# A change to a kernel

A Trainium2 kernel in raw Bass. Each change is traced through the code before it is run; then its result is given, and at the end why.

## The inputs

From the reference program:

~~~python
D_MODEL = 1024
BATCH = 1
SEQ = 256
DEPTH = 1
MIX_WIDTH = D_MODEL
POOL_WIDTH = MIX_WIDTH // 2
POOL_WINDOWS = (2, 4, 8, 16)
N_POOL_GROUPS = len(POOL_WINDOWS)
POOL_GROUP_WIDTH = POOL_WIDTH // N_POOL_GROUPS
ATTN_WIDTH = MIX_WIDTH - POOL_WIDTH
HEAD_DIM = 64
N_HEADS = ATTN_WIDTH // HEAD_DIM
IN_WIDTH = POOL_WIDTH + 3 * ATTN_WIDTH + N_HEADS
D_FF = 4 * D_MODEL
BLOCK_Q = 128
LN_EPS = 1e-5
NEG_INF = -1e30
ALPHA = float((2.0 * DEPTH) ** 0.25)
BETA = float((8.0 * DEPTH) ** -0.25)
DEPTH_2 = 2
N_MIXERS = 4
EPS = 1e-6
D_FF_2 = 2816
REL_BUCKETS = 32
REL_MAX_DIST = 2048
REL_HEADS = 8
A_HEADS = 8
A_HEAD_DIM = D_MODEL // A_HEADS
IDX_HEADS = 8
IDX_DIM = 64
TOPK_MAX = 256
Q_BLOCK = 128
A_SPLITS = (D_MODEL, 2 * D_MODEL, 3 * D_MODEL,
            3 * D_MODEL + IDX_HEADS * IDX_DIM,
            3 * D_MODEL + IDX_HEADS * IDX_DIM + IDX_DIM)
A_IN = 3 * D_MODEL + IDX_HEADS * IDX_DIM + IDX_DIM + IDX_HEADS
B_CHUNK = 128
B_HALF = 3 * D_MODEL
B_GROUPS = 8
def setup_inputs(seed=0):
    out = dict(first_inputs(seed))
    for name, value in second_inputs(seed + 1).items():
        if name != "x":
            out[name + "_2"] = value
    return out
def setup_inputs(seed=0):
    import zlib
    import numpy as np
    out = dict(_drawn_inputs(seed))
    spreads = {}
    factors = {'b_b_in_2': 3.995, 'b_ln_g_2': 3.398, 'b_ln_b_2': 8.0, 'b_b_sp_2': 3.303}
    for name, (base, spread) in spreads.items():
        noise = np.random.default_rng([zlib.crc32(name.encode()), seed]).standard_normal(out[name].shape)
        drawn = base * np.exp(spread * noise) if base else spread * noise
        out[name] = __import__('jax').numpy.asarray(drawn.astype(out[name].dtype))
    for name, factor in factors.items():
        out[name] = (out[name] * factor).astype(out[name].dtype)
    return out
~~~

## The kernel

This version passes the check below. Parts that the changes do not touch are left out, as marked.

~~~python
from collections import namedtuple
from contextlib import ExitStack
import numpy as np
import concourse.bass as bass
from concourse import mybir
F32 = mybir.dt.float32
F32R = mybir.dt.float32r
ACT = mybir.ActivationFunctionType
ALU = mybir.AluOpType
AX_X = mybir.AxisListType.X
P = 128
SEQ = 256
TT = SEQ // P
D = 1024
KD = D // P
N = 512
SLAB = 2048
RAW = 3
RING = 6
VW = 1024
VRING = 3
WIDTH = 512
HEADS = 8
DH1, DH2 = 64, 128
DI = 64
DFF1, DFF2, HALF_B = 4096, 2816, 3072
GROUP_B = HALF_B // 8
TOPK = 64
# ... lines 29 to 32 left out
BUCKETS, MAX_DIST = 32, 2048
DISTS = 384
# ... lines 35 to 38 left out
def column_slabs(w, cols):
    part = w[:, cols].reshape(2, 4, P, N)
# ... lines 41 to 43 left out
def wide_slab(w):
    out = np.zeros((KD, P, 256), w.dtype)
    out[:, :, :w.shape[1]] = w.reshape(KD, P, -1)
    return out.transpose(1, 0, 2).reshape(1, P, SLAB)
# ... lines 48 to 55 left out
class Splits:
    def __init__(self, one, total):
        self.next, self.one, self.total = 0, one, total
    def upto(self, end):
        while self.next < min(end, self.total):
            self.one(self.next)
            self.next += 1
def spread(ap, dims):
    return bass.AP(tensor=ap.tensor, offset=ap.offset, ap=[ap.ap[0]] + dims)
# ... lines 65 to 76 left out
def build(nc, dr):
    with ExitStack() as ctx:
        def sb(name, shape, dt=F32):
            return ctx.enter_context(nc.sbuf_tensor(name, shape, dt))
        def also(name, shape, words):
            return nc.alloc_sbuf_tensor_at(name, shape, F32, offset=nc.sbuf_base - 4 * words)
        def sem(name):
            return ctx.enter_context(nc.semaphore(name))
        def stage(name, signals, first=0, count=0):
            return namedtuple(name, "first end " + signals)(
                first, first + count, *[sem(f"{name}_{s}") for s in signals.split()])
# ... lines 88 to 94 left out
        hl = sb("hl", [P, 2, 2, N], F32R)
# ... lines 96 to 98 left out
        reg = sb("reg", [P, 7168])
        idr = sb("idr", [P, P], F32R)
        idf = sb("idf", [P, P])
        causal = sb("causal", [P, P])
        st = sb("st", [P, 192])
        acc = ctx.enter_context(nc.psum_tensor("acc", [P, 4, N], F32))
# ... lines 105 to 111 stand in the diff
        VB, WSP = 0, 6144
        raw_loaded = [sem(f"raw_loaded{i}") for i in range(RAW)]
        vec_loaded = [sem(f"vec_loaded{i}") for i in range(VRING)]
        hi_done, lo_done, slab_used = sem("hi_done"), sem("lo_done"), sem("slab_used")
        const_loaded, half_set, idr_ready = sem("const_loaded"), sem("half_set"), sem("idr_ready")
        small_loaded, bands_loaded, h_loaded = sem("small_loaded"), sem("bands_loaded"), sem("h_loaded")
        x_loaded, x_hi, x_lo = [sem("x_loaded0"), sem("x_loaded1")], sem("x_hi"), sem("x_lo")
        table_ready, table_copied = sem("table_ready"), sem("table_copied")
        table_stored, tables_stored = sem("table_stored"), sem("tables_stored")
        bias_loaded, wsp_loaded, wsp_masked = sem("bias_loaded"), sem("wsp_loaded"), sem("wsp_masked")
        vector_step, stored = sem("vector_step"), sem("stored")
        LAYER = "var_ready eps_added rstd_ready"
        FUSED = "unit_ready gate_ready hid_ready hl_hi hl_ready tp_ready ht_ready acc_ready"
        PROJ = "unit_ready evac"
        ATT = ("sc_ready bias_ready p_ready tp_ready pt_ready pv_ready att_ready "
# ... lines 127 to 130 left out
        def norm_stage(i, split_to=0):
            return Norm(TT * max(i - 1, 0), 2 * TT * i, split_to, *norm_sems)
        at = [0]
        def slabs(n):
# ... lines 135 to 141 stand in the diff
        l0 = stage("l0", LAYER)
        mlp = stage("mlp", FUSED, **slabs(4 * (DFF1 // 512)))
        l1 = stage("l1", LAYER)
        ffa = stage("ffa", FUSED, **slabs(3 * (DFF2 // 256)))
        a_in = stage("a_in", PROJ, **slabs(15))
        idx = stage("idx", "rel_ready relu_ready rel_used sel_ready")
        att2 = stage("att2", ATT)
        a_out = stage("a_out", "acc_ready", **slabs(4))
# ... lines 150 to 155 left out
        SLABS = at[0]
# ... lines 157 to 159 left out
        n0, n1, n2, n3, n4, n5, n6, n7 = (norm_stage(i, end) for i, end in enumerate(
            (f_mlp.start, f_ffa.start, ffa.end + RING, f_ffb.start, f_ffc.start, ffc.end + RING,
             f_ffd.start, 0)))
        def unit_list(stg, parts):
            out, m, ready = [], stg.first, 0
            for kind, dest, step, factor in parts:
                for i in range(1 if kind == "wide" else 2):
                    last = kind == "wide" or i == 1
                    ready += not last
                    out.append(Unit(
                        kind=kind, m=m, i=i, last=last, to=dest + i * step, factor=factor,
                        wait=(slab_used, m + (1 if kind == "wide" else 2)) if last
                        else (stg.unit_ready, ready)))
# ... lines 173 to 190 stand in the diff
        def half_of(head):
            return 64 * (head % 4 // 2), (2 * (head // 4) + head % 2) * SEQ
# ... lines 193 to 196 left out
        def key_blocks(g):
            return sum(t + 1 for t, _ in GROUPS[:g])
        def xn_tile(t):
            return hid[:, :] if t == 0 else hlf[:, 1, :]
        def acc_done(eng, src, t):
            if t == 0:
                eng.wait_ge(src.acc_ready, 1)
            else:
                eng.wait_ge(slab_used, src.end)
        def unit_done(eng, stg, f, c, t, i):
            if t == 0:
                eng.wait_ge(stg.unit_ready, c + 1 + i * f.period)
            else:
                eng.wait_ge(slab_used, f.up[c] + 2 + i * f.slabs)
# ... lines 211 to 324 left out
        def _(act):
# ... lines 326 to 330 left out
            splits = Splits(hi, SLABS)
# ... lines 332 to 350 left out
            def fused(stg, f, gate, width):
# ... lines 352 to 357 left out
                def turned(c, t, i):
                    for j in range(f.rows):
                        g = f.rows * (2 * c + t) + j
                        act.wait_ge(stg.tp_ready, g + 1 + i * 2 * f.rows * f.period)
                        nc.scalar.activation(ht[:, t, :, 2 * j:2 * j + 2, :],
                                             tp[:, g % 2, :].rearrange("p (i q n) -> p i q n", i=2, q=2),
                                             ACT.Copy).then_inc(stg.ht_ready, 1)
# ... lines 365 to 386 left out
            def silu_gate(stg, f, n):
                def gate(c, t, i):
                    unit_done(act, stg, f, c, t, i)
                    if c == 0:
                        act.wait_ge(n.rstd_ready, n.tiles + t + 1)
# ... lines 392 to 400 left out
                  .then_inc(mlp.gate_ready, 1)
            def gelu_gate(c, t, i):
# ... lines 403 to 409 stand in the diff
                        act.wait_ge(a.tp_ready, key_blocks(g))
# ... lines 411 to 421 stand in the diff
                        act.wait_ge(a.pv_ready, g)
                    for kb in range(GROUPS[g][0] + 1):
                        n = key_blocks(g) + kb
                        act.wait_ge(a.tp_ready, n + 1)
                        nc.scalar.activation(ptf[:, place_of(g) + kb * N:place_of(g) + (kb + 1) * N],
                                             tp[:, n % 2, :], ACT.Copy).then_inc(a.pt_ready, 1)
                def to_xt(t):
                    for j in range(tiles // 4):
                        tp_to_xt(a.xtp_ready, tiles // 4 * t + j, base + 4 * j, t, a.hi_ready)
                exps(0)
                exps(1)
                between()
                turned(0)
# ... lines 435 to 440 stand in the diff
                to_xt(1)
            for j in range(2):
                act.dma_start(hlf[:, j, :], dr["x_turned"][:, j, :]).then_inc(x_loaded[j], 16)
            for j in range(2):
                act.wait_ge(x_loaded[j], 16)
                nc.scalar.activation(xt[:, 0, 4 * j:4 * j + 4, :].rearrange("p k n -> p (k n)"),
                                     hlf[:, j, :], ACT.Copy).then_inc(x_hi, 1)
                splits.upto(j + 1)
# ... lines 449 to 456 stand in the diff
                    act.wait_ge(gates.abs_ready, 1)
# ... lines 458 to 471 stand in the diff
            fused(ffa, f_ffa, silu_gate(ffa, f_ffa, n1), 256)
            norm(n2, first=True)
            def relus(g):
# ... lines 475 to 477 left out
                keys = 4 * P * (GROUPS[g][0] + 1)
                nc.scalar.activation(by_head(hlf[:, g % 2, 0:keys]), scores_of(g), ACT.Relu, scale=DI ** -0.5)\
                  .then_inc(idx.relu_ready, 1)
            for n, u in enumerate(A_UNITS):
# ... lines 482 to 489 stand in the diff
            fused(ffc, f_ffc, silu_gate(ffc, f_ffc, n4), 256)
            norm(n5)
            for n, u in enumerate(B_UNITS):
                splits.upto(u.m + RING)
                v = reg[:, u.to:u.to + N]
                act.wait_ge(b_in.evac, n + 1)
# ... lines 496 to 502 left out
        def _(dve):
            steps = [0]
            def step(ins):
                steps[0] += 1
                ins.then_inc(vector_step, 1)
                dve.wait_ge(vector_step, steps[0])
            def lo(m, f=None, i=0):
                dve.wait_ge(hi_done, m + 1 + (i * f.slabs if f else 0))
                nc.vector.tensor_tensor(wlo[:, m % RING, :], raw[:, m % RAW, :], whi[:, m % RING, :],
                                        ALU.subtract).then_inc(lo_done, 1)
            splits = Splits(lo, SLABS)
            def half(t, j):
# ... lines 515 to 523 left out
            def layer(l, src, t, v, after=None):
# ... lines 525 to 539 left out
                for j in range(2):
                    ins = nc.vector.scalar_tensor_tensor(
# ... lines 542 to 556 left out
            def add_acc(n, src, t, factor, v=None):
# ... lines 558 to 560 left out
                for j in range(2):
                    ins = nc.vector.scalar_tensor_tensor(half(t, j), acc[:, 2 * t + j, :], factor, half(t, j),
# ... lines 563 to 619 left out
            def mixed_unit(c, t, i):
# ... lines 621 to 634 left out
                for g, a, b in mix_pieces(c):
                    y = hid[:, t * N + a:t * N + b]
                    ins = nc.vector.scalar_tensor_tensor(y, mm[:, 1, a:b], st[:, BSP + g:BSP + g + 1], y,
# ... lines 638 to 641 left out
            def normalize_v(c, t):
# ... lines 643 to 647 left out
                step(nc.vector.scalar_tensor_tensor(x, x, st[:, MV + 2 * t:MV + 2 * t + 1],
                                                    vec_of(v, N, (c % 2) * N), ALU.subtract, ALU.mult))
# ... lines 650 to 656 stand in the diff
                    s = scores_of(g)
                    post(g, s)
                    if g >= 2:
                        dve.wait_ge(a.p_ready, g - 1)
                    mx, neg = st[:, MX:MX + 4], st[:, NEG + 4 * (g % 2):NEG + 4 * (g % 2) + 4]
                    step(nc.vector.tensor_reduce(mx, s, AX_X, ALU.max))
                    if a is att1:
                        cq = st[:, CQ + 8 * t + 4 * hh:CQ + 8 * t + 4 * hh + 4]
                        step(nc.vector.tensor_tensor(mx, mx, cq, ALU.add))
                        nc.vector.tensor_tensor(neg, cq, mx, ALU.subtract).then_inc(a.bias_ready, 1)
                    else:
# ... lines 668 to 674 stand in the diff
                    hh = GROUPS[g][1]
                    nc.vector.tensor_tensor(by_head(att[:, hh * 4 * width:(hh + 1) * 4 * width]),
# ... lines 677 to 680 left out
                def turned(t):
                    for j in range(tiles // 4):
                        tp_to_xt(a.hi_ready, tiles // 4 * t + j, base + 4 * j, t, a.xt_ready)
# ... lines 684 to 694 stand in the diff
            def evacuate(stg, n, u):
                dve.wait_ge(*u.wait)
                if u.kind == "wide" and stg is w_in:
                    nc.vector.tensor_scalar(reg[0:HEADS, GZ:GZ + SEQ], mm[0:HEADS, n % 2, 0:SEQ],
                                            st[0:HEADS, BF:BF + 1], None, ALU.add).then_inc(gates.z_ready, 1)
                    return
                if u.kind == "wide":
                    nc.vector.tensor_copy(reg[:, KI:KI + SEQ], mm[:, n % 2, 0:SEQ])
                    nc.vector.tensor_scalar(st[:, WI:WI + 16], mm[:, n % 2, SEQ:SEQ + 16],
                                            HEADS ** -0.5, None, ALU.mult).then_inc(stg.evac, 1)
                    return
                to = hid[:, u.i * N:(u.i + 1) * N] if u.to < N and u.kind == "turned" and u is not None \
                    and stg is a_in and u.m == A_UNITS[QI_UNIT].m else reg[:, u.to:u.to + N]
                if u.factor is None:
                    ins = nc.vector.tensor_copy(to, mm[:, n % 2, :])
                else:
                    ins = nc.vector.tensor_scalar(to, mm[:, n % 2, :], u.factor, None, ALU.mult)
                ins.then_inc(stg.evac, 1)
            for j in range(2):
                k = slice(4 * j, 4 * j + 4)
                dve.wait_ge(x_hi, j + 1)
                nc.vector.tensor_tensor(xt[:, 1, k, :].rearrange("p k n -> p (k n)"), hlf[:, j, :],
                                        xt[:, 0, k, :].rearrange("p k n -> p (k n)"), ALU.subtract)\
                  .then_inc(x_lo, 1)
# ... lines 719 to 725 stand in the diff
                    z, e = reg[0:HEADS, GZ:GZ + SEQ], reg[0:HEADS, GE:GE + SEQ]
                    cf = reg[0:HEADS, CF:CF + SEQ]
                    dve.wait_ge(gates.ln_ready, 1)
                    step(nc.vector.scalar_tensor_tensor(z, z, 0.0, e, ALU.min, ALU.subtract))
                    step(nc.vector.tensor_tensor_scan(cf, reg[0:HEADS, ONES:ONES + SEQ], z, 0.0,
# ... lines 731 to 747 stand in the diff
                for p in range(2):
                    dve.wait_ge(pool.y_ready, p + 1)
# ... lines 750 to 754 left out
                          .then_inc(pool.y_scaled, 1)
                dve.wait_ge(pool.hi_ready, 1)
# ... lines 757 to 765 stand in the diff
                to_xt(n0, t)
            fused(mlp, f_mlp, squared_unit, N)
            for t in range(TT):
                layer(l1, mlp, t, 2).then_inc(n1.sum_ready, 1)
                dve.wait_ge(n1.sum_ready, n1.tiles + t + 1)
# ... lines 771 to 775 left out
            norm(n2, ffa, 0.5, 5, first=True)
# ... lines 777 to 783 stand in the diff
                    w = WI + 8 * t + 4 * hh + i
                    if hh == 0 and i == 0:
                        step(nc.vector.tensor_scalar(score, rel, st[:, w:w + 1], 0.0, ALU.mult, ALU.add))
                    elif i < 3:
                        step(nc.vector.scalar_tensor_tensor(score, rel, st[:, w:w + 1], score,
                                                            ALU.mult, ALU.add))
                    else:
# ... lines 791 to 812 stand in the diff
                keys = P * (t + 1)
                bias = htf[:, :].rearrange("p (i n) -> p i n", i=HEADS)[:, 4 * hh:4 * hh + 4, SEQ - keys:SEQ]
# ... lines 815 to 822 stand in the diff
            fused(ffc, f_ffc, gated_unit(ffc, f_ffc), 256)
# ... lines 824 to 829 left out
            for n, u in enumerate(B_UNITS):
# ... lines 831 to 833 left out
                if n < 2:
                    dve.wait_ge(n5.rstd_ready, n5.tiles + n + 1)
                nc.vector.scalar_tensor_tensor(reg[:, u.to:u.to + N], mm[:, n % 2, :],
                                               st[:, RSTD + u.i:RSTD + u.i + 1],
                                               vec_of(9 + n // 4, N, (n // 2 % 2) * N), ALU.mult, ALU.add)\
                  .then_inc(b_in.evac, 1)
# ... lines 840 to 853 left out
        def _(pe):
            def product(out, a, b, first, last):
                nc.tensor.matmul(out, a[0], b[0], start=first, stop=False)
                nc.tensor.matmul(out, a[0], b[1], start=False, stop=False)
                return nc.tensor.matmul(out, a[1], b[0], start=False, stop=last)
            def x_tile(k, t):
                return [xt[:, i, k, t * P:(t + 1) * P] for i in range(2)]
# ... lines 861 to 864 left out
            def row(m, k, half):
                return [w[:, m % RING, k * D + half * N:k * D + (half + 1) * N] for w in (whi, wlo)]
            def wide(m, k, start, n):
# ... lines 868 to 879 left out
            def project(stg, n, u, between=None):
                if n >= 2:
                    if stg is not w_in or n - 2 < GATE_UNIT:
                        pe.wait_ge(stg.evac, n - 1)
                    elif n - 2 == GATE_UNIT:
                        pe.wait_ge(gates.z_ready, 1)
                    else:
                        pe.wait_ge(stg.evac, n - 2)
                if u.kind == "tokens":
                    token_unit(n % 2, u.m, u.i, u.last, stg.unit_ready, between=between)
                elif u.kind == "turned":
                    for j in range(2):
                        for k in range(KD):
                            if k % 4 == 0:
                                pe.wait_ge(lo_done, u.m + k // 4 + 1)
# ... lines 895 to 897 left out
                            if u.last and j == 1 and k % 4 == 3:
                                ins.then_inc(slab_used, 1)
                    if not u.last:
                        ins.then_inc(stg.unit_ready, 1)
                else:
                    pe.wait_ge(lo_done, u.m + 1)
                    for k in range(KD):
                        ins = product(mm[:, n % 2, 0:SEQ], wide(u.m, k, 0, P), x_all(k), k == 0, k == KD - 1)
                    if stg is a_in:
                        for t in range(TT):
                            for k in range(KD):
# ... lines 909 to 931 stand in the diff
                    g = 2 * t + j
                    pe.wait_ge(n.xn_ready, n.halves + g + 1)
                    if g >= 2:
                        pe.wait_ge(n.xt_ready, n.halves + g - 1)
                    for k in range(4):
                        ins = nc.tensor.transpose(tp[:, g % 2, k * P:(k + 1) * P],
                                                  src[:, (4 * j + k) * P:(4 * j + k + 1) * P], idf[:, :])
                    ins.then_inc(n.tp_ready, 1)
            def fused(stg, f, norm, following=None, source=None, spatial=None, at=4):
# ... lines 941 to 987 left out
                if norm is not None:
                    if at == KD:
                        turn_tile()
                    pe.wait_ge(norm.xt_ready, norm.halves + 4)
# ... lines 992 to 1005 left out
                down(last, 0, 0)
# ... lines 1007 to 1024 stand in the diff
                        n = key_blocks(g) + kb
                        if n >= 2:
                            pe.wait_ge(a.pt_ready, n - 1)
                        for i in range(4):
                            p = place_of(g) + (i * (t + 1) + kb) * P
# ... lines 1030 to 1036 stand in the diff
                        for kb in range(t + 1):
                            p = place_of(g) + kb * N + i * P
                            ins = nc.tensor.matmul(mm[:, g % 2, i * width:(i + 1) * width], ptf[:, p:p + P],
                                                   value(kb, 4 * hh + i), start=kb == 0, stop=kb == t)
                    ins.then_inc(a.pv_ready, 1)
                def turn_att(t):
                    pe.wait_ge(a.att_ready, 2 * t + 2)
                    for j in range(tiles // 4):
                        g = tiles // 4 * t + j
                        if g >= 2:
                            pe.wait_ge(a.xt_ready, g - 1)
                        for k in range(4):
                            ins = nc.tensor.transpose(tp[:, g % 2, k * P:(k + 1) * P],
                                                      att[:, (4 * j + k) * P:(4 * j + k + 1) * P], idf[:, :])
                        ins.then_inc(a.xtp_ready, 1)
# ... lines 1052 to 1069 stand in the diff
                             reg[0:BUCKETS, BUCK:BUCK + DISTS], start=True, stop=True).then_inc(table_ready, 1)
            pe.wait_ge(gates.cf_ready, 1)
            pe.wait_ge(const_loaded, 32)
            for t in range(TT):
# ... lines 1074 to 1088 stand in the diff
                    return nc.tensor.matmul(out, reg[:, U1 + t * N + g * P:U1 + t * N + (g + 1) * P],
                                            band[:, b:b + P], start=first, stop=last)
# ... lines 1091 to 1097 left out
                for p in range(2):
                    pe.wait_ge(pool.d_copied, p + 1)
                    for q in range(2):
                        g = 2 * p + q
                        ins = nc.tensor.matmul(mm[:, p, q * SEQ:(q + 1) * SEQ],
                                               reg[:, POOLW + g * P:POOLW + (g + 1) * P],
                                               htf[:, g * SEQ:(g + 1) * SEQ], start=True, stop=True)
# ... lines 1105 to 1113 stand in the diff
            pe.wait_ge(n1.xt_ready, n1.halves + 2)
            fused(ffa, f_ffa, n1, at=KD)
            turn_norm(n2, 0)
            pe.wait_ge(n2.xt_ready, n2.halves + 2)
            def index_scores(g):
                t, hh = GROUPS[g]
                if g == 0:
                    pe.wait_ge(a_in.evac, QI_UNIT + 1)
                if g >= 2:
                    pe.wait_ge(idx.relu_ready, g - 1)
                keys = P * (t + 1)
                for i in range(4):
                    head = 4 * hh + i
                    r, c = half_of(head)
                    ins = nc.tensor.matmul(scores_of(g)[:, i, :],
# ... lines 1129 to 1149 stand in the diff
            fused(ffc, f_ffc, n4, lambda: turn_norm(n5, 0))
            pe.wait_ge(n5.xt_ready, n5.halves + 2)
            for n, u in enumerate(B_UNITS):
                project(b_in, n, u, (4, lambda: turn_norm(n5, 1)) if n == 0 else None)
                if n == 0:
                    pe.wait_ge(n5.xt_ready, n5.halves + 4)
            pe.wait_ge(b_in.evac, len(B_UNITS))
# ... lines 1157 to 1167 left out
            pe.wait_ge(n6.xt_ready, n6.halves + 2)
            fused(ffd, f_ffd, n6)
def mix_pieces(c):
    out, at = [], c * N
    while at < (c + 1) * N:
        g = at // GROUP_B
        end = min((g + 1) * GROUP_B, (c + 1) * N)
# ... lines 1175 to 1187 left out
def bucket_rows():
    d = np.maximum(SEQ - 1 - np.arange(DISTS), 0)
    half = BUCKETS // 2
# ... lines 1191 to 1193 left out
def kernel(**inputs):
# ... lines 1195 to 1197 left out
    x, w_in, w_mix = a["x"][0], a["w_in"][0], a["a_w_in_2"][0]
    q = WIDTH
    fout = 4 * WIDTH
    gate = np.zeros((D, P), w_in.dtype)
    gate[:, :HEADS] = w_in[:, fout:fout + HEADS]
    qi, ki = 3 * D, 3 * D + HEADS * DI
    key = w_mix[:, ki:ki + DI]
    index = np.concatenate([key, key, w_mix[:, ki + DI:ki + DI + HEADS]], 1)
# ... lines 1206 to 1210 left out
    def cols(w, start):
        return column_slabs(w, np.r_[start:start + N])
    def paired(w, start):
# ... lines 1214 to 1225 stand in the diff
           ffn(1, 1)])
    g2 = a["norm_g_2"]
# ... lines 1228 to 1231 left out
    for j in range(3):
        part = slice(j * D, (j + 1) * D)
# ... lines 1234 to 1262 left out
~~~

## The check

Each version is built for the chip and then run in the instruction-level simulator with its race detector on. The run must end, and the outputs must be finite and agree with the reference within bounds. A version can fail by a data race, a semaphore race, a deadlock, NaN or inf, wrong values, a read of memory that it has not written, or a refusal by the build. The simulator fills memory that was never written with NaN and refuses most reads of bytes that still belong to an earlier tile. The race detector takes semaphore waits and drains, with what follows from them, as order. Queue order serves between TensorE's matmuls and transposes, except in the row-tile case below; on another engine it does not order a compute instruction's write after an earlier compute instruction's read, whatever the distance. It also counts as data races, when nothing orders them, two engines on one PSUM bank and 32-partition quadrant, reads included; two matmuls from different row tiles of one tiling mode into one bank and quadrant; and two Pool instructions in which different Q7 cores both read or both write the same 16 partitions, the cores being counted from each operand's start partition. A wait on an engine's compute instruction covers its earlier compute instructions. Most reads of SBUF or PSUM bytes last written under another tensor's name are refused, padding included.

## Change 1, to the kernel above

~~~diff
--- before.py
+++ after.py
@@ -105,7 +105,7 @@
         mm = ctx.enter_context(nc.psum_tensor("mm", [P, 2, N], F32))
         tp = ctx.enter_context(nc.psum_tensor("tp", [P, 2, N], F32))
         SQ, RSTD, VAR, MV, BN, WI, BSP, PSC, BF, LRSTD = 0, 2, 4, 6, 10, 82, 98, 106, 110, 166
-        CQ, MX, NEG, RS, REC, HALF, TOP = 112, 128, 132, 140, 148, 152, 156
+        CQ, MX, NEG, RS, REC, HALF, TOP = 112, 128, 132, 168, 148, 152, 156
         U1, V1, QT1, KT1, CF, NCF, GZ, GE = 0, 1024, 2048, 3072, 4096, 4352, 4608, 4864
         POOLW, BUCK, TABLE, REL, ONES = 5120, 5632, 6016, 6400, 6656
         QT2, KT2, V2, KI, SCORE, SEL = 0, 2048, 4096, 6144, 6400, 6656
@@ -135,7 +135,7 @@
             at[0] += n
             return dict(first=at[0] - n, count=n)
         w_in = stage("w_in", PROJ, **slabs(9))
-        gates = stage("gates", "z_ready abs_ready exp_ready ln_ready cf_ready cq_ready cq_copied")
+        gates = stage("gates", "z_ready abs_ready exp_ready ln_ready cf_ready nc_hi nc_ready cq_ready")
         pool = stage("pool", "d_ready d_copied y_ready y_scaled hi_ready xt_ready")
         att1 = stage("att1", ATT)
         w_out = stage("w_out", "acc_ready", **slabs(4))
@@ -173,18 +173,20 @@
                 m += 1 if kind == "wide" else 2
             assert m == stg.end
             return out
-        IN_UNITS = unit_list(w_in, [("tokens", U1, N, None), ("wide", 0, 0, None), ("tokens", V1, N, None),
-                                    ("turned", QT1, N, DH1 ** -0.5), ("turned", KT1, N, None)])
+        IN_UNITS = unit_list(w_in, [("tokens", V1, N, None), ("wide", 0, 0, None), ("turned", QT1, N, DH1 ** -0.5),
+                                    ("turned", KT1, N, None), ("tokens", U1, N, None)])
         A_UNITS = unit_list(a_in, [("tokens", V2, D, None), ("wide", 0, 0, None), ("turned", -1, N, None),
-                                   ("tokens", V2 + N, D, None),
                                    ("turned", QT2, N, None), ("turned", QT2 + D, N, None),
-                                   ("turned", KT2, N, None), ("turned", KT2 + D, N, None)])
+                                   ("turned", KT2, N, None), ("turned", KT2 + D, N, None),
+                                   ("tokens", V2 + N, D, None)])
         B_UNITS = unit_list(b_in, [("tokens", VB + c * N, HALF_B, None) for c in range(HALF_B // N)])
         GATE_UNIT = 2
         QI_UNIT = 4
-        INDEX_AFTER = {6: 0, 8: 1, 10: 2, 12: 3}
+        INDEX_AFTER = {4: 0, 5: 1, 8: 2, 9: 3}
+        SELECT_AFTER = {6: (0, 0), 7: (0, 1), 10: (1, 0), 11: (1, 1)}
         GROUPS = [(t, hh) for t in range(TT) for hh in range(2)]
         ptf, att = hlf[:, 0, :], hlf[:, 1, :]
+        nc_hi, nc_lo = hl[0:HEADS, 1, 1, 0:SEQ], hl[0:HEADS, 1, 1, SEQ:2 * SEQ]
         def scores_of(g):
             pair = acc[:, 2 * (g % 2):2 * (g % 2) + 2, :].rearrange("p b (i n) -> p (b i) n", i=2)
             return pair[:, :, 0:P * (GROUPS[g][0] + 1)]
@@ -403,7 +405,7 @@
                 act.wait_ge(mixb.unit_taken, 2 * c + t + 1 + i * 2 * f_mix.period)
                 nc.scalar.activation(hid[:, t * N:(t + 1) * N], hid[:, t * N:(t + 1) * N],
                                      ACT.Gelu_apprx_tanh).then_inc(mixb.gate_ready, 1)
-            def attention(a, tiles, base, between):
+            def attention(a, tiles, base, end, between):
                 def exps(g):
                     act.wait_ge(a.bias_ready, g + 1)
                     if g >= 2:
@@ -411,11 +413,11 @@
                     keys = P * (GROUPS[g][0] + 1)
                     s = scores_of(g)
                     for i in range(4):
-                        r = 4 * (g % 2) + i
+                        n, r = NEG + 4 * (g % 2) + i, RS + 4 * g + i
                         ins = nc.scalar.activation(
                             hid[:, place_of(g) + i * keys:place_of(g) + (i + 1) * keys],
-                            s[:, i, :], ACT.Exp, bias=st[:, NEG + r:NEG + r + 1],
-                            accum_out=st[:, RS + r:RS + r + 1])
+                            s[:, i, :], ACT.Exp, bias=st[:, n:n + 1],
+                            accum_out=st[:, r:r + 1])
                     ins.then_inc(a.p_ready, 1)
                 def turned(g):
                     if g >= 2:
@@ -435,6 +437,7 @@
                 turned(1)
                 exps(2)
                 to_xt(0)
+                splits.upto(end)
                 turned(2)
                 exps(3)
                 turned(3)
@@ -449,8 +452,8 @@
             splits.upto(4)
             act.wait_ge(const_loaded, 32)
             nc.scalar.activation(idr[:, :], idf[:, :], ACT.Copy).then_inc(idr_ready, 1)
-            for u in IN_UNITS:
-                if u is IN_UNITS[GATE_UNIT + 2]:
+            for n, u in enumerate(IN_UNITS):
+                if n == GATE_UNIT + 2:
                     z, e = reg[0:HEADS, GZ:GZ + SEQ], reg[0:HEADS, GE:GE + SEQ]
                     act.wait_ge(gates.z_ready, 1)
                     nc.scalar.activation(e, z, ACT.Abs).then_inc(gates.abs_ready, 1)
@@ -458,14 +461,15 @@
                     nc.scalar.activation(e, e, ACT.Exp, scale=-1.0).then_inc(gates.exp_ready, 1)
                     act.wait_ge(gates.exp_ready, 1)
                     nc.scalar.activation(e, e, ACT.Ln, bias=1.0).then_inc(gates.ln_ready, 1)
+                if n == GATE_UNIT + 4:
+                    act.wait_ge(gates.cf_ready, 1)
+                    nc.scalar.activation(nc_hi, reg[0:HEADS, NCF:NCF + SEQ], ACT.Copy).then_inc(gates.nc_hi, 1)
                 splits.upto(u.m + RING)
             def pooled():
                 act.wait_ge(pool.y_scaled, 4)
                 nc.scalar.activation(xt[:, 0, 0:4, :].rearrange("p k n -> p (k n)"), htf[:, 1024:2048],
                                      ACT.Copy).then_inc(pool.hi_ready, 1)
-                splits.upto(w_in.end + RING)
-            attention(att1, WIDTH // P, WIDTH // P, pooled)
-            splits.upto(w_out.first + RING)
+            attention(att1, WIDTH // P, WIDTH // P, w_in.end + RING, pooled)
             norm(n0, squares=False)
             fused(mlp, f_mlp, relu_gate, N)
             norm(n1)
@@ -482,8 +486,7 @@
                 splits.upto(u.m + RING)
                 if n in INDEX_AFTER:
                     relus(INDEX_AFTER[n])
-            attention(att2, D // P, 0, lambda: splits.upto(a_in.end + RING))
-            splits.upto(a_out.first + RING)
+            attention(att2, D // P, 0, a_in.end + RING, lambda: None)
             norm(n3)
             fused(ffb, f_ffb, silu_gate(ffb, f_ffb, n3), 256)
             norm(n4)
@@ -650,7 +653,7 @@
                 nc.vector.scalar_tensor_tensor(x, x, st[:, LRSTD + t:LRSTD + t + 1],
                                                vec_of(v + 1, N, (c % 2) * N), ALU.mult, ALU.add)\
                   .then_inc(vln.done, 1)
-            def attention(a, width, tiles, base, post, between):
+            def attention(a, width, tiles, base, end, post, between):
                 def maxima(g):
                     t, hh = GROUPS[g]
                     dve.wait_ge(a.sc_ready, g + 1)
@@ -668,7 +671,7 @@
                         nc.vector.tensor_scalar(neg, mx, -1.0, None, ALU.mult).then_inc(a.bias_ready, 1)
                 def scaled(g):
                     dve.wait_ge(a.pv_ready, g + 1)
-                    r = RS + 4 * (g % 2)
+                    r = RS + 4 * g
                     step(nc.vector.reciprocal(st[:, REC:REC + 4], st[:, r:r + 4]))
                     if g == 2:
                         dve.wait_ge(a.xtp_ready, tiles // 4)
@@ -684,11 +687,13 @@
                 maxima(0)
                 maxima(1)
                 between()
+                maxima(2)
                 scaled(0)
-                maxima(2)
                 scaled(1)
+                splits.upto(end - 1)
+                turned(0)
                 maxima(3)
-                turned(0)
+                splits.upto(end)
                 scaled(2)
                 scaled(3)
                 turned(1)
@@ -719,7 +724,7 @@
                 splits.upto(j + 1)
             step(nc.vector.memset(reg[0:HEADS, ONES:ONES + SEQ], 1.0))
             dve.wait_ge(small_loaded, 6 * 16)
-            for n, u in enumerate(IN_UNITS):
+            for n, u in enumerate(IN_UNITS[:-1]):
                 splits.upto(u.m + RING)
                 evacuate(w_in, n, u)
                 if n == GATE_UNIT + 3:
@@ -731,17 +736,22 @@
                                                       ALU.mult, ALU.add))
                     nc.vector.tensor_scalar(reg[0:HEADS, NCF:NCF + SEQ], cf, -1.0, None, ALU.mult)\
                       .then_inc(gates.cf_ready, 1)
-            dve.wait_ge(table_ready, 1)
-            nc.vector.tensor_copy(reg[0:HEADS, TABLE:TABLE + DISTS], tp[0:HEADS, 1, 0:DISTS])\
-              .then_inc(table_copied, 1)
-            dve.wait_ge(gates.cq_ready, 1)
-            step(nc.vector.tensor_copy(st[:, CQ:CQ + 16], tp[:, 0, 0:16]))
+                    dve.wait_ge(gates.nc_hi, 1)
+                    nc.vector.tensor_tensor(nc_lo, reg[0:HEADS, NCF:NCF + SEQ], nc_hi, ALU.subtract)\
+                      .then_inc(gates.nc_ready, 1)
+                if n == len(IN_UNITS) - 2:
+                    dve.wait_ge(table_ready, 1)
+                    nc.vector.tensor_copy(reg[0:HEADS, TABLE:TABLE + DISTS], tp[0:HEADS, 1, 0:DISTS])\
+                      .then_inc(table_copied, 1)
+                    dve.wait_ge(gates.cq_ready, 1)
+                    step(nc.vector.tensor_copy(st[:, CQ:CQ + 16], tp[:, 0, 0:16]))
             dve.wait_ge(const_loaded, 32)
             def mask_diagonal(g, s):
                 keys = P * (GROUPS[g][0] + 1)
                 d = s[:, :, keys - P:keys]
                 step(nc.vector.tensor_tensor(d, d, spread(causal[:, :], [[0, 4], [1, P]]), ALU.add))
             def pooled():
+                evacuate(w_in, len(IN_UNITS) - 1, IN_UNITS[-1])
                 for p in range(2):
                     dve.wait_ge(pool.d_ready, p + 1)
                     nc.vector.tensor_copy(htf[:, p * N:(p + 1) * N], mm[:, p, :]).then_inc(pool.d_copied, 1)
@@ -757,9 +767,7 @@
                 nc.vector.tensor_tensor(xt[:, 1, 0:4, :].rearrange("p k n -> p (k n)"), htf[:, D:2 * D],
                                         xt[:, 0, 0:4, :].rearrange("p k n -> p (k n)"), ALU.subtract)\
                   .then_inc(pool.xt_ready, 1)
-                splits.upto(w_in.end + RING)
-            attention(att1, DH1, WIDTH // P, WIDTH // P, mask_diagonal, pooled)
-            splits.upto(w_out.first + RING)
+            attention(att1, DH1, WIDTH // P, WIDTH // P, w_in.end + RING, mask_diagonal, pooled)
             dve.wait_ge(h_loaded, 16 * TT)
             for t in range(TT):
                 layer(l0, w_out, t, 0, lambda j, ins: ins.then_inc(n0.xn_ready, 1))
@@ -777,7 +785,7 @@
             def index(g):
                 t, hh = GROUPS[g]
                 keys = P * (t + 1)
-                score, sel = reg[:, SCORE:SCORE + keys], reg[:, SEL + t * SEQ:SEL + t * SEQ + keys]
+                score = reg[:, SCORE:SCORE + keys]
                 dve.wait_ge(idx.relu_ready, g + 1)
                 for i in range(4):
                     rel = hlf[:, g % 2, i * keys:(i + 1) * keys]
@@ -791,22 +799,28 @@
                         nc.vector.scalar_tensor_tensor(score, rel, st[:, w:w + 1], score, ALU.mult, ALU.add)\
                           .then_inc(idx.rel_used, 1)
                         dve.wait_ge(idx.rel_used, g + 1)
-                if hh == 0:
-                    return
-                diagonal = reg[:, SCORE + keys - P:SCORE + keys]
-                step(nc.vector.tensor_tensor(diagonal, diagonal, causal[:, :], ALU.add))
-                for r in range(TOPK // 8):
+            def select(t, part):
+                keys = P * (t + 1)
+                score, sel = reg[:, SCORE:SCORE + keys], reg[:, SEL + t * SEQ:SEL + t * SEQ + keys]
+                if part == 0:
+                    diagonal = reg[:, SCORE + keys - P:SCORE + keys]
+                    step(nc.vector.tensor_tensor(diagonal, diagonal, causal[:, :], ALU.add))
+                for r in range(TOPK // 16):
                     step(nc.vector.max(out=st[:, TOP:TOP + 8], in_=score))
                     step(nc.vector.match_replace(out=score, in_to_replace=st[:, TOP:TOP + 8],
                                                  in_values=score, imm_value=TAKEN))
+                if part == 0:
+                    return
                 step(nc.vector.tensor_scalar(sel, score, TAKEN / 2, MASKED, ALU.is_gt, ALU.mult))
                 diagonal = reg[:, SEL + t * SEQ + keys - P:SEL + t * SEQ + keys]
                 step(nc.vector.tensor_tensor(diagonal, diagonal, causal[:, :], ALU.add))
-            for n, u in enumerate(A_UNITS):
+            for n, u in enumerate(A_UNITS[:-1]):
                 splits.upto(u.m + RING)
                 evacuate(a_in, n, u)
                 if n in INDEX_AFTER:
                     index(INDEX_AFTER[n])
+                if n in SELECT_AFTER:
+                    select(*SELECT_AFTER[n])
             dve.wait_ge(bias_loaded, 16)
             def bias_and_select(g, s):
                 t, hh = GROUPS[g]
@@ -815,8 +829,8 @@
                 step(nc.vector.scalar_tensor_tensor(s, s, DH2 ** -0.5, bias, ALU.mult, ALU.add))
                 sel = reg[:, SEL + t * SEQ:SEL + t * SEQ + keys]
                 step(nc.vector.tensor_tensor(s, s, spread(sel, [[0, 4], [1, keys]]), ALU.add))
-            attention(att2, DH2, D // P, 0, bias_and_select, lambda: splits.upto(a_in.end + RING))
-            splits.upto(a_out.first + RING)
+            attention(att2, DH2, D // P, 0, a_in.end + RING, bias_and_select,
+                      lambda: evacuate(a_in, len(A_UNITS) - 1, A_UNITS[-1]))
             norm(n3, a_out, 1.0, 6)
             fused(ffb, f_ffb, gated_unit(ffb, f_ffb), 256)
             norm(n4, ffb, 0.5, 7)
@@ -909,23 +923,19 @@
                                 ins = product(mm[:, n % 2, SEQ + 8 * t:SEQ + 8 * t + 8], x_tile(k, t),
                                               wide(u.m, k, P, 8), k == 0, k == KD - 1)
                     ins.then_inc(slab_used, 1)
-            def out_slabs(stg, following=None):
+            def out_slab(stg, t, j):
                 n = stg.end - stg.first
-                for t in range(TT):
-                    for j in range(n):
-                        m = stg.first + j
-                        if t == 0:
-                            pe.wait_ge(lo_done, m + 1)
-                        elif j == n - 1 and following is not None:
-                            following()
-                        for k in range(2):
-                            for half in range(2):
-                                ins = product(acc[:, 2 * t + half, :], x_tile(2 * j + k, t), row(m, k, half),
-                                              j == 0 and k == 0, j == n - 1 and k == 1)
-                        if t == 1:
-                            ins.then_inc(slab_used, 1)
-                        elif j == n - 1:
-                            ins.then_inc(stg.acc_ready, 1)
+                m = stg.first + j
+                if t == 0:
+                    pe.wait_ge(lo_done, m + 1)
+                for k in range(2):
+                    for half in range(2):
+                        ins = product(acc[:, 2 * t + half, :], x_tile(2 * j + k, t), row(m, k, half),
+                                      j == 0 and k == 0, j == n - 1 and k == 1)
+                if t == 1:
+                    ins.then_inc(slab_used, 1)
+                elif j == n - 1:
+                    ins.then_inc(stg.acc_ready, 1)
             def turn_norm(n, t, src=None):
                 src = xn_tile(t) if src is None else src
                 for j in range(2):
@@ -1007,18 +1017,18 @@
                 down(last - 1, 1, 0)
                 turn(last, 1, 0)
                 down(last, 1, 0)
-            def attention(a, score, value, width, between):
+            def attention(a, score, value, width, out, between, following):
                 tiles = HEADS * width // P
-                def scores(g):
+                def scores(g, turn_after=None):
                     t, hh = GROUPS[g]
                     if g >= 2:
                         pe.wait_ge(a.p_ready, g - 1)
-                    keys = P * (t + 1)
-                    s = scores_of(g)
                     for i in range(4):
-                        ins = score(s[:, i, :], t, 4 * hh + i, keys)
+                        if i == turn_after:
+                            turn_att(0)
+                        ins = score(scores_of(g)[:, i, :], t, 4 * hh + i, P * (t + 1))
                     ins.then_inc(a.sc_ready, 1)
-                def values(g):
+                def turn_probs(g):
                     t, hh = GROUPS[g]
                     pe.wait_ge(a.p_ready, g + 1)
                     for kb in range(t + 1):
@@ -1030,7 +1040,9 @@
                             ins = nc.tensor.transpose(tp[:, n % 2, i * P:(i + 1) * P], hid[:, p:p + P],
                                                       idf[:, :])
                         ins.then_inc(a.tp_ready, 1)
-                    pe.wait_ge(a.pt_ready, key_blocks(g + 1) if g < 3 else 6)
+                def values(g):
+                    t, hh = GROUPS[g]
+                    pe.wait_ge(a.pt_ready, key_blocks(g) + t + 1)
                     if g >= 2:
                         pe.wait_ge(a.att_ready, g - 1)
                     for i in range(4):
@@ -1052,18 +1064,35 @@
                 scores(0)
                 scores(1)
                 between()
+                turn_probs(0)
+                turn_probs(1)
+                scores(2)
                 values(0)
-                scores(2)
                 values(1)
-                scores(3)
-                turn_att(0)
+                scores(3, turn_after=2)
+                if a is att1:
+                    pe.wait_ge(pool.xt_ready, 1)
                 pe.wait_ge(a.xt_ready, tiles // 4)
+                turn_probs(2)
+                out_slab(out, 0, 0)
                 values(2)
+                turn_probs(3)
+                out_slab(out, 0, 1)
                 values(3)
+                out_slab(out, 0, 2)
+                out_slab(out, 0, 3)
                 turn_att(1)
-                pe.wait_ge(a.xt_ready, tiles // 2)
+                if a is att2:
+                    pe.wait_ge(a.xt_ready, tiles // 2)
+                out_slab(out, 1, 0)
+                out_slab(out, 1, 1)
+                if a is att1:
+                    pe.wait_ge(a.xt_ready, tiles // 2)
+                out_slab(out, 1, 2)
+                following()
+                out_slab(out, 1, 3)
             pe.wait_ge(x_lo, 1)
-            for n, u in enumerate(IN_UNITS):
+            for n, u in enumerate(IN_UNITS[:-1]):
                 project(w_in, n, u, (4, lambda: pe.wait_ge(x_lo, 2)) if n == 0 else None)
             pe.wait_ge(small_loaded, 6 * 16)
             nc.tensor.matmul(tp[0:HEADS, 1, 0:DISTS], reg[0:BUCKETS, REL:REL + HEADS],
@@ -1074,15 +1103,20 @@
                 ins = nc.tensor.transpose(tp[:, 0, 8 * t:8 * t + 8], reg[0:HEADS, CF + t * P:CF + (t + 1) * P],
                                           idf[0:HEADS, 0:HEADS])
             ins.then_inc(gates.cq_ready, 1)
-            pe.wait_ge(w_in.evac, len(IN_UNITS) - 1)
+            pe.wait_ge(w_in.evac, len(IN_UNITS) - 3)
+            pe.wait_ge(gates.nc_ready, 1)
+            pe.wait_ge(idr_ready, 1)
             def score1(out, t, head, keys):
                 r, c = half_of(head)
                 nc.tensor.matmul(out, reg[r:r + 64, QT1 + c + t * P:QT1 + c + (t + 1) * P],
                                  reg[r:r + 64, KT1 + c:KT1 + c + keys], start=True, stop=False)
-                return nc.tensor.matmul(out, spread(idf[0:HEADS, head:head + 1], [[0, P]]),
-                                        reg[0:HEADS, NCF:NCF + keys], start=False, stop=True)
+                pick = spread(idr[0:HEADS, head:head + 1], [[0, P]])
+                nc.tensor.matmul(out, pick, nc_hi[:, 0:keys], start=False, stop=False)
+                return nc.tensor.matmul(out, pick, nc_lo[:, 0:keys], start=False, stop=True)
             def pooled():
+                project(w_in, len(IN_UNITS) - 1, IN_UNITS[-1])
                 pe.wait_ge(bands_loaded, 16)
+                pe.wait_ge(w_in.evac, len(IN_UNITS) - 1)
                 band = h[:, :, :].rearrange("p t d -> p (t d)")
                 def banded(out, t, kind, g, first, last):
                     b = (4 * kind + g) * P
@@ -1105,9 +1139,8 @@
                     ins.then_inc(pool.y_ready, 1)
                 pe.wait_ge(pool.y_scaled, 4)
             attention(att1, score1, lambda kb, head: reg[:, V1 + kb * N + head * DH1:
-                                                         V1 + kb * N + (head + 1) * DH1], DH1, pooled)
-            pe.wait_ge(pool.xt_ready, 1)
-            out_slabs(w_out, lambda: turn_norm(n0, 0, h[:, 0, :]))
+                                                         V1 + kb * N + (head + 1) * DH1],
+                      DH1, w_out, pooled, lambda: turn_norm(n0, 0, h[:, 0, :]))
             pe.wait_ge(n0.xt_ready, n0.halves + 2)
             pe.wait_ge(idr_ready, 1)
             fused(mlp, f_mlp, n0, lambda: turn_norm(n1, 0), h[:, 1, :], at=KD)
@@ -1129,21 +1162,24 @@
                                            hid[r:r + 64, c + t * P:c + (t + 1) * P],
                                            reg[r:r + 64, KI:KI + keys], start=True, stop=True)
                 ins.then_inc(idx.rel_ready, 1)
-            for n, u in enumerate(A_UNITS):
+            for n, u in enumerate(A_UNITS[:-1]):
                 project(a_in, n, u, (6, lambda: turn_norm(n2, 1)) if n == 0 else None)
                 if n == 0:
                     pe.wait_ge(n2.xt_ready, n2.halves + 4)
                 if n in INDEX_AFTER:
                     index_scores(INDEX_AFTER[n])
-            pe.wait_ge(a_in.evac, len(A_UNITS))
+            pe.wait_ge(a_in.evac, len(A_UNITS) - 2)
             pe.wait_ge(idx.relu_ready, 4)
             def score2(out, t, head, keys):
                 c = head * SEQ
                 return nc.tensor.matmul(out, reg[:, QT2 + c + t * P:QT2 + c + (t + 1) * P],
                                         reg[:, KT2 + c:KT2 + c + keys], start=True, stop=True)
+            def last_unit():
+                project(a_in, len(A_UNITS) - 1, A_UNITS[-1])
+                pe.wait_ge(a_in.evac, len(A_UNITS))
             attention(att2, score2, lambda kb, head: reg[:, V2 + kb * D + head * DH2:
-                                                         V2 + kb * D + (head + 1) * DH2], DH2, lambda: None)
-            out_slabs(a_out, lambda: turn_norm(n3, 0))
+                                                         V2 + kb * D + (head + 1) * DH2],
+                      DH2, a_out, last_unit, lambda: turn_norm(n3, 0))
             pe.wait_ge(n3.xt_ready, n3.halves + 2)
             fused(ffb, f_ffb, n3, lambda: turn_norm(n4, 0))
             pe.wait_ge(n4.xt_ready, n4.halves + 2)
@@ -1214,12 +1250,12 @@
         heads = start + np.arange(HEADS * 64).reshape(2, 2, 2, 64)
         return column_slabs(w, heads.transpose(0, 2, 1, 3).reshape(-1))
     slabs = np.concatenate(
-        [cols(w_in, 0), wide_slab(gate), cols(w_in, 3 * q), paired(w_in, q), paired(w_in, 2 * q),
+        [cols(w_in, 3 * q), wide_slab(gate), paired(w_in, q), paired(w_in, 2 * q), cols(w_in, 0),
          row_slabs(a["w_out"][0]),
          fused_slabs(a["w_mlp1"][0], a["w_mlp2"][0], 512, DFF1 // 512, lambda c: np.r_[512 * c:512 * c + 512]),
          ffn(0, 0),
-         cols(w_mix, 2 * D), wide_slab(index), paired(w_mix, qi), cols(w_mix, 2 * D + N),
-         cols(w_mix, 0), cols(w_mix, N), cols(w_mix, D), cols(w_mix, D + N),
+         cols(w_mix, 2 * D), wide_slab(index), paired(w_mix, qi),
+         cols(w_mix, 0), cols(w_mix, N), cols(w_mix, D), cols(w_mix, D + N), cols(w_mix, 2 * D + N),
          row_slabs(a["a_w_out_2"][0]), ffn(0, 1), ffn(1, 0)]
         + [cols(b_in, HALF_B + N * c) for c in range(HALF_B // N)]
         + [fused_slabs(b_in, a["b_w_out_2"][0], 512, HALF_B // 512, lambda c: np.r_[512 * c:512 * c + 512]),
~~~

### Trace

1. Hunks in order.
- `RS` moves from 140 to 168 in `st`.
- `gates` drops `cq_copied` and gains `nc_hi` and `nc_ready`.
- Unit lists: a tokens part goes to the end of each (U1 in `IN_UNITS`, V2 + N in `A_UNITS`), `INDEX_AFTER` changes, and `SELECT_AFTER`, `nc_hi` and `nc_lo` (slices of `hl`) are new.
- ACT attention: RS is per group, and `splits.upto(end)` follows `to_xt(0)`. The ACT input loop writes `nc_hi`.
- DVE attention: `maxima(2)` comes before `scaled(0)`, and the splits and `turned(0)` move. The DVE input loop stops one unit early, writes `nc_lo`, and copies table and CQ in its last trip. `pooled` evacuates unit 8. `index` is cut into `index` and `select`.
- PE: `out_slab` works piecewise, `turn_probs` is split from `values`, `turn_att(0)` sits inside `scores(3)`, and the last unit is projected in `between`. `score1` uses F32R picks.
- Host: slab order.

2. `st` columns. `RS + 4 * g + i` reaches 168+15 = 183, below 192. `LRSTD` takes 166 and 167, `TOP` 156 to 163. No overlap among the printed names. Separate slots matter because `exps(2)` may now precede `scaled(0)`; `r = RS + 4 * g` on DVE matches.

3. Unit order against slabs. IN_UNITS: V1 n=0,1 (m=0), wide n=2 (m=2), QT n=3,4 (m=3), KT n=5,6 (m=5), U1 n=7,8 (m=7). Host: `cols(w_in, 3 * q)`, gate, q, 2q, `cols(w_in, 0)`. They agree. `a_in` has 15 units: V 0,1; wide 2; QI 3,4; Q 5-8; K 9-12; V 13,14. The host moves `2 * D + N` to the end likewise.

4. PE waits on evac. Wide does not increment `w_in.evac`. `len(IN_UNITS) - 3` = 6 counts units 0,1,3,4,5,6, so V1, QT and KT are ready. `project` for n=8 waits for 6, so bank 0 is free of unit 6. In `pooled`, evac 8 covers units 7 and 8 before `mm[:, p]` is written and U1 read. For `a_in`, 13 covers units 0 to 12, all Q and K; 15 is waited on before V is read.

5. Gate chain: can it lock? ACT n=4 takes `z_ready`, from DVE n=2, and makes ln. ACT n=5 does `upto(11)`: hi(10) reuses the slot of slab 4, finished by PE unit 4. DVE n=5 does `upto(11)`, evacuates, takes ln_ready, gives cf_ready, waits for `nc_hi`. ACT n=6 waits for cf_ready and gives nc_hi. ACT needs nothing more from DVE between, so there is no cycle.

6. Where does `nc_hi` live? Lines 96 to 98 are left out; `hlf` may alias `hl`. Then `nc_hi` is `hlf[:, 1, 512:768]` and `nc_lo` is 768:1024. att1 writes and turns only `att[:, 0:512]` (8*64), so it neither overwrites nor reads them. The earlier x reads of `hlf` are ordered before `nc_hi` through x_hi, DVE and cf_ready, and before `nc_lo` through x_lo, PE and the unit wait. Both are written and read under `hl`.

7. `score1` operands. Stationary `idr[0:8]` with step 0 is F32R, moving `nc_hi` is F32R, contraction 8. PE waits for nc_ready and idr_ready. The q·k matmul opens with start=True, the picks add. Rows r=0 heads fill one bank of the pair and r=64 heads the other, and the picks keep the 8-row shape of the former idf one. The Trainium skill does not say that F32R refuses a zero step; a small doubt stays. hi plus lo keeps the precision.

8. att1 by hand, PE against ACT and DVE. `key_blocks` = 0,1,2,4,6. turn_probs(0) waits for p_ready 1, which follows DVE's CQ and table copies, so `tp` is free; turn_probs(1) uses bank 1. scores(2) waits for p_ready 1, so acc banks 0,1 are free. `values(0)` takes pt_ready 1, `values(1)` 2. scores(3) waits for p_ready 2; `turn_att(0)` waits for att_ready 2, which scaled(1) gives, and both tp banks were emptied by pt_ready 2.

9. ACT: turned(0), turned(1), exps(2) (bias_ready 3, tp_ready 2, so `hid` is free), to_xt(0), `upto(15)`. DVE: scaled(1), `upto(14)`. lo(13) needs hi(13), which ACT issues after to_xt(0). Does to_xt(0) need DVE? It needs xtp_ready, from PE, from att_ready 2, already given. hi(14) needs slab 8 used, done by unit 8; its raw slot needs lo(11), done at DVE n=7 with `upto(13)`. So DVE goes on to turned(0), PE gets xt_ready 1, turn_probs(2) runs, turned(2) follows, then exps(3) with tp_ready 4 and bias_ready 4. The ring drains.

10. Out slabs in `acc`. out_slab(0, 0) writes banks 0,1 after turn_probs(2) waited for p_ready 3, so exps(2) has read them. DVE and ACT still on banks 2,3 touch other banks. out_slab(1, ·) comes after p_ready 4. Transposes and values in between use tp and mm, so no start flag clears the open group. lo_done 13 is reached by `upto(13)`.

11. xt contents. att1 base is 4: slabs j=0,1 read k=0..3 under `pool.xt_ready`, j=2,3 read k=4..7 after xt_ready 1 for t=0 and 2 for t=1. att2: xt_ready 2 for t=0, 4 before t=1. The xt writes of k=4..7 in att1 and all those of att2 follow `turn_att`, later in PE order than the last projection, and a wait on PE covers it; those of k=0..3 in att1 follow the matmuls of `pooled`, which also come after that projection. `following()` writes both tp banks after the last xt_ready wait.

12. Same-engine order on DVE: scaled(0) and scaled(1) are now adjacent, and the second reciprocal rewrites REC, read by scaled(0)'s product. The steps of maxima(2) used to separate them. Lines 677 to 680 are left out. However, scaled(2) and scaled(3) were already adjacent before, and pv_ready 4 does not follow from att_ready 3: values(3) waits only for att_ready 2. A checked version with that pair must hold a wait in the unseen part of `scaled`, and that wait serves every g. This leans on an inference, so some risk stays.

13. MX and NEG: maxima(2) has a step in `post` before `mx` is rewritten, and waits for p_ready 1 before NEG slot 0.

14. Index and select. index(0) after n=4, index(1) after 5, select(0) after 6 and 7, index(2) after 8, index(3) after 9, select(1) after 10 and 11. SCORE is reused only after sel of t=0 is stepped. Rounds: 64//16 = 4, twice, equal to the old 8. PE's index_scores(0) waits for evac 5, after DVE's n2 work on acc and after QI is in `hid`. ACT at n=5 does upto(F+11), needing slab F+4, used by unit 4; no cycle. relu_ready 4 frees acc before scores(0).

15. att2 splits: the loop ends at upto(end+4), covering a_out's four slabs; the remaining two wait for slabs end-2 and end-1, used by unit 14 in `last_unit`. DVE evacuates that unit in `between`, after maxima(1), and PE projects it after scores(1). The bank is free at evac 13.

16. Weighing: no fault follows from the printed lines. The riskiest new access is the REC rewrite in scaled(1), closed only by inference from the old scaled(2)/scaled(3) pair. Next comes `nc_hi` in `hl`, closed by `act.wait_ge(gates.cf_ready, 1)` and `pe.wait_ge(gates.nc_ready, 1)`. The forecast is a pass; were it to fail, a data race would be the likeliest form.

Verdict before the run: it passes the check (chance of passing: 82 in 100).

### Result

The version passed the check.

## Why change 1 passed

A near version failed with a data race:

~~~text
RaceCondition: Single-core race (core 0)
WRITE(st) without proper synchronization with prior op READ(st) which is DVE instruction #51, but this WRITE is only synchronized with DVE instructions through #50.
Prior Instruction I-1662 : DVE Reciprocal wait:S[att1_pv_ready]>=1 out=[dt.float32@st_set+148:[[192, 128], [1, 4]]] in=[dt.float32@st_set+140:[[192, 128], [1, 4]]]  update:S[vector_step]++1
Current Instruction I-319 : ACT Activation wait:S[att1_tp_ready]>=2 out=[dt.float32@hid_set:[[1024, 128], [1, 256]], dt.float32@st_set+140:[[192, 128], [1, 1]]] in=[dt.float32@acc_set:[[2048, 128], [1, 256]], dt.float32@st_set+132:[[192, 128], [1, 1]], 1, 0] func=ActivationFunctionType.Exp 
~~~

From that version to this one:

~~~diff
--- before.py
+++ after.py
@@ -106,5 +106,5 @@
         tp = ctx.enter_context(nc.psum_tensor("tp", [P, 2, N], F32))
         SQ, RSTD, VAR, MV, BN, WI, BSP, PSC, BF, LRSTD = 0, 2, 4, 6, 10, 82, 98, 106, 110, 166
-        CQ, MX, NEG, RS, REC, HALF, TOP = 112, 128, 132, 140, 148, 152, 156
+        CQ, MX, NEG, RS, REC, HALF, TOP = 112, 128, 132, 168, 148, 152, 156
         U1, V1, QT1, KT1, CF, NCF, GZ, GE = 0, 1024, 2048, 3072, 4096, 4352, 4608, 4864
         POOLW, BUCK, TABLE, REL, ONES = 5120, 5632, 6016, 6400, 6656
@@ -414,9 +414,9 @@
                     s = scores_of(g)
                     for i in range(4):
-                        r = 4 * (g % 2) + i
+                        n, r = NEG + 4 * (g % 2) + i, RS + 4 * g + i
                         ins = nc.scalar.activation(
                             hid[:, place_of(g) + i * keys:place_of(g) + (i + 1) * keys],
-                            s[:, i, :], ACT.Exp, bias=st[:, NEG + r:NEG + r + 1],
-                            accum_out=st[:, RS + r:RS + r + 1])
+                            s[:, i, :], ACT.Exp, bias=st[:, n:n + 1],
+                            accum_out=st[:, r:r + 1])
                     ins.then_inc(a.p_ready, 1)
                 def turned(g):
@@ -672,5 +672,5 @@
                 def scaled(g):
                     dve.wait_ge(a.pv_ready, g + 1)
-                    r = RS + 4 * (g % 2)
+                    r = RS + 4 * g
                     step(nc.vector.reciprocal(st[:, REC:REC + 4], st[:, r:r + 4]))
                     if g == 2:
~~~

The change lets softmax group 2 overlap with the scaling of group 0. DVE now runs `maxima(2)` before `scaled(0)`, so ACT's `exps(2)` can start before the reciprocal of group 0 has read its row sums. `exps(2)` waits for `bias_ready` 3 and `tp_ready` 2. Neither covers `scaled(0)`, which waits for `pv_ready` 1 and comes after `maxima(2)` on DVE.

The near version kept `RS + 4 * (g % 2)`, so groups 0 and 2 shared columns 140 to 143. Its message names that pair: the DVE Reciprocal reading `st_set+140` at `pv_ready` 1, and the ACT Exp writing `st_set+140` after `tp_ready` 2, synchronized with DVE only through #50 while the read is #51.

The deciding rule, a write must be ordered after an earlier read by another engine, comes from the check and the message. The passing version gives each group its own columns: `RS + 4 * g + i` on ACT and `r = RS + 4 * g` on DVE, columns 168 to 183 of 192. In the kernel before the change `scaled(0)` stood ahead of `maxima(2)`, so `bias_ready` 3 followed the reciprocal and protected the shared slot. NEG still has two slots; `dve.wait_ge(a.p_ready, g - 1)` protects those.

The trace in hindsight. The forecast was right. Step 2 decided it: it saw that `exps(2)` may precede `scaled(0)` and that the per-group RS slot answers this; the near version's message confirms exactly that pair. Recounted: 168+15 = 183 below 192, first slab 7 for unit 7, `key_blocks` 0,1,2,4,6, rounds 64//16 = 4 twice. Step 12 rested on left-out lines of `scaled` for the REC rewrite; the pass settles that doubt for the checker. Step 6 rested on a guess that `hlf` aliases `hl`, and step 7 left the zero-step F32R operand open; build and simulator accepted both, while a chip was not run. Step 16 ranked REC above the row sums, although the near fault lay in the row sums.

To carry over. When a consumer is moved behind the producer of a later group, recheck every two-slot buffer they share: the signal that used to follow the read may now be sent before it, so the slot needs a further copy or a new wait.
